# A change to a kernel

A Trainium2 kernel in Tile. Each change is traced through the code before it is run; then its result is given, and at the end why.

## The inputs

From the reference program:

~~~python
D_MODEL = 1024
BATCH = 1
SEQ = 1024
DEPTH = 1
HEAD_DIM = 64
RET_HEADS = 8
DSA_HEADS = 8
RET_WIDTH = RET_HEADS * HEAD_DIM
DSA_WIDTH = DSA_HEADS * HEAD_DIM
MIX_WIDTH = RET_WIDTH + DSA_WIDTH
IDX_HEADS = 8
IDX_DIM = 64
TOPK_MAX = 256
RET_CHUNK = 128
Q_BLOCK = 128
D_FF = 2816
CONV_WIDTH = 3
ROPE_THETA = 10000.0
EPS = 1e-6
IN_SIZES = (RET_WIDTH, RET_WIDTH, RET_WIDTH, RET_WIDTH,
            DSA_WIDTH, HEAD_DIM, HEAD_DIM,
            IDX_HEADS * IDX_DIM, IDX_DIM, IDX_HEADS)
IN_WIDTH = 4 * RET_WIDTH + DSA_WIDTH + 2 * HEAD_DIM + IDX_HEADS * IDX_DIM + IDX_DIM + IDX_HEADS
kernel_name = "hymba_retention_dsa_convglu_sandwich"
_drawn_inputs = setup_inputs
def setup_inputs(seed: int = 0) -> dict:
    key = jax.random.key(seed)
    ks = jax.random.split(key, 11)
    f32 = jnp.float32
    nrm = lambda k, shape, scale: jax.random.normal(k, shape, f32) * scale
    gain = lambda k: 1.0 + 0.02 * jax.random.normal(k, (DEPTH, D_MODEL), f32)
    return {
        "x": jax.random.normal(ks[0], (BATCH, SEQ, D_MODEL), f32),
        "mix_norm_pre": gain(ks[1]),
        "mix_norm_post": gain(ks[2]),
        "w_in": nrm(ks[3], (DEPTH, D_MODEL, IN_WIDTH), D_MODEL ** -0.5),
        "w_out": nrm(ks[4], (DEPTH, MIX_WIDTH, D_MODEL), MIX_WIDTH ** -0.5),
        "ffn_norm_pre": gain(ks[5]),
        "ffn_norm_post": gain(ks[6]),
        "w_up": nrm(ks[7], (DEPTH, D_MODEL, 2 * D_FF), D_MODEL ** -0.5),
        "conv_w": nrm(ks[8], (DEPTH, CONV_WIDTH, 2 * D_FF), CONV_WIDTH ** -0.5),
        "conv_b": nrm(ks[9], (DEPTH, 2 * D_FF), 0.01),
        "w_down": nrm(ks[10], (DEPTH, D_FF, D_MODEL), D_FF ** -0.5),
    }
def setup_inputs(seed=0):
    import zlib
    import numpy as np
    out = dict(_drawn_inputs(seed))
    spreads = {}
    factors = {'mix_norm_post': 3.387, 'ffn_norm_pre': 3.242, 'ffn_norm_post': 4.76, 'conv_b': 6.842}
    for name, (base, spread) in spreads.items():
        noise = np.random.default_rng([zlib.crc32(name.encode()), seed]).standard_normal(out[name].shape)
        drawn = base * np.exp(spread * noise) if base else spread * noise
        out[name] = __import__('jax').numpy.asarray(drawn.astype(out[name].dtype))
    for name, factor in factors.items():
        out[name] = (out[name] * factor).astype(out[name].dtype)
    return out
~~~

## The kernel

This version passes the check below. Parts that the changes do not touch are left out, as marked.

~~~python
import math
from contextlib import ExitStack
import numpy as np
import concourse.bass as bass
import concourse.tile as tile
from concourse import mybir
from concourse._compat import with_exitstack
import concourse._compat as _compat
def _warn_once_fixed(msg, *args, **kwargs):
    kwargs.pop("level", None)
_compat.warn_once_per_call_stack = _warn_once_fixed
_compat.log.warn_once_per_call_stack = _warn_once_fixed
# ... lines 13 to 23 left out
P = 128
S = 1024
D = 1024
T = S // P
K = D // P
HD = 64
FF = 2816
NFT = FF // P
NSTEP = NFT // 2
# ... lines 33 to 36 left out
MISC = 200
# ... lines 38 to 42 left out
def hybrid_layer(ctx: ExitStack, tc: tile.TileContext, io, out):
    nc = tc.nc
    pe, act, dve, pool, sp = nc.tensor, nc.scalar, nc.vector, nc.gpsimd, nc.sync
    glob = ctx.enter_context(tc.tile_pool(name="glob", bufs=1))
    wpool = ctx.enter_context(tc.tile_pool(name="wpool", bufs=NW))
    rpool = ctx.enter_context(tc.tile_pool(name="rpool", bufs=NRAW))
    psb = ctx.enter_context(tc.tile_pool(name="psb", bufs=2, space=PSUM))
    psm = ctx.enter_context(tc.tile_pool(name="psm", bufs=1, space=PSUM))
    pst = ctx.enter_context(tc.tile_pool(name="pst", bufs=2, space=PSUM))
    ctx.enter_context(tc.manual_schedule())
    def big_ps():
        return psb.tile([P, 1024], F32, name="big")
    def mm_ps(i):
        return psm.tile([P, 512], F32, name=("ma", "mb")[i % 2])
    def tr_ps():
        return pst.tile([P, 512], F32, name="tr")
    h_dram = tc.dram_tile([T, P, D], F32, name="h_scratch")
    BIG = glob.tile([P, T, 2, K, P], F32R, name="BIG")
# ... lines 61 to 64 left out
    ss = glob.tile([P, T], F32, name="ss")
    s3 = glob.tile([P, T, 3], F32, name="s3")
    rstd1 = glob.tile([P, T], F32, name="rstd1")
    ajunk = glob.tile([P, S], mybir.dt.uint8, name="ajunk")
# ... lines 69 to 73 left out
    def sumsq(src, acc):
        n = src.shape[-1]
        act.activation(ajunk[:, :n], src, AF.Square, accum_out=acc)
    def split(hi, lo, src, lo_eng):
        act.copy(hi, src)
        lo_eng.tensor_tensor(lo, src, hi.bitcast(F32), op=ALU.subtract)
    def flat(x):
        return x.rearrange("p a b -> p (a b)")
# ... lines 82 to 94 left out
    WM, WO, WF = 0, 6 * K, 8 * K
    wt, wraw = {}, {}
    st_ = {"dma": 0, "split": 0, "free": NW}
    def w_dma():
        while st_["dma"] < min(st_["split"] + NRAW, len(wlist)):
            i = st_["dma"]
            wraw[i] = rpool.tile([P, 512], F32, name="raw")
            sp.dma_start(wraw[i], wlist[i])
            st_["dma"] += 1
    def tick(n=1, eng=None):
        for _ in range(n):
            i = st_["split"]
            if i < min(st_["free"], len(wlist)):
                w = wpool.tile([P, 2, 512], F32R, name="w")
                split(w[:, 0], w[:, 1], wraw.pop(i), eng or pool)
                wt[i] = w
                st_["split"] += 1
            w_dma()
    def w_free(used):
        st_["free"] = max(st_["free"], used + NW)
    def w_need(n):
        while st_["split"] < n:
            assert st_["split"] < st_["free"]
            tick()
    def mm3(ps, lh, ll, rh, rl, start, stop):
# ... lines 120 to 133 stand in the diff
    VV = pa.tile([P, T, 192], F32R, name="VV")
    isc = pa.tile([P, off(T)], F32, name="isc")
    cmask = pa.tile([P, P], F32, name="cmask")
    cbias = pa.tile([P, 2 * P], F32, name="cbias")
# ... lines 138 to 142 left out
    proj_stack = att.enter_context(ExitStack())
    prope = proj_stack.enter_context(tc.tile_pool(name="rope", bufs=1, reuse_waits="tile"))
    ropeC = prope.tile([P, T, HD], F32, name="ropeC")
    ropeS = prope.tile([P, T, HD], F32, name="ropeS")
    def rope(eng, dst, tmp, src, t, h):
        cb = ropeC[:, t, None, :].to_broadcast([P, h, HD])
        sb = ropeS[:, t, None, :].to_broadcast([P, h, HD])
        eng.tensor_tensor(dst, src, cb, op=ALU.mult)
        eng.tensor_tensor(tmp[:, :, 0:32], src[:, :, 32:64], sb[:, :, 0:32], op=ALU.mult)
        eng.tensor_tensor(tmp[:, :, 32:64], src[:, :, 0:32], sb[:, :, 32:64], op=ALU.mult)
        eng.tensor_tensor(dst, dst, tmp, op=ALU.add)
    def head_T(st, qT, g):
        tr = tr_ps()
        for j in range(4):
            pe.transpose(tr[:, j * P:(j + 1) * P], flat(st[:, 4 * g + j]).bitcast(F32), ident)
        act.copy(flat(qT[:, 4 * g:4 * g + 4, :]), tr)
    def dots(big, qT, h, kk, N):
        for c in range(0, N, 512):
            e = min(c + 512, N)
            pe.matmul(big[:, c:e], qT[:, h, :], kk[:, 0, c:e], start=True, stop=False)
            pe.matmul(big[:, c:e], qT[:, h, :], kk[:, 1, c:e], start=False, stop=True)
    with ExitStack() as p1:
        pi = p1.enter_context(tc.tile_pool(name="ik", bufs=1, reuse_waits="tile"))
        ik = pi.tile([P, 2, S], F32R, name="ik")
        with ExitStack() as p0:
            pwm = p0.enter_context(tc.tile_pool(name="wmisc", bufs=1, reuse_waits="tile"))
            px = p0.enter_context(tc.tile_pool(name="xin", bufs=2, reuse_waits="tile"))
            px3 = p0.enter_context(tc.tile_pool(name="xin3", bufs=3, reuse_waits="tile"))
            pw = p0.enter_context(tc.tile_pool(name="miscw", bufs=2, reuse_waits="tile"))
            wm = pwm.tile([P, 2, K, MISC], F32R, name="wm")
            xs = {}
            def x_dma(t):
                xr = px.tile([P, K, P], F32, name="xr")
                sp.dma_start(xr, io["xT"][t].rearrange("p (k n) -> p k n", k=K))
# ... lines 177 to 194 stand in the diff
                mst[t] = (raw, rot)
# ... lines 196 to 205 stand in the diff
            def misc_T(t):
                st = mst.pop(t)
                tr = tr_ps()
                for j in range(4):
                    pe.transpose(tr[:, j * P:(j + 1) * P],
                                 st[:, j // 2, j % 2].rearrange("p a b -> p (a b)").bitcast(F32), ident)
                ts = slice(t * P, (t + 1) * P)
                tv = tr.rearrange("p (a b) -> p a b", a=4)
                act.copy(ik[:, :, ts], tv[:, 0:2])
                dve.tensor_copy(ak[:, :, ts], tv[:, 2:4])
            wr = []
            xs[0] = (px.tile([P, K, P], F32, name="xr"),)
            sp.dma_start(xs[0][0], io["xT"][0].rearrange("p (k n) -> p k n", k=K))
            for hf in range(2):
                wr.append(px3.tile([P, D], F32, name="xt")[:, :4 * MISC].rearrange("p (a b) -> p a b", a=4))
                act.dma_start(wr[hf], io["w_misc"][:, 4 * hf:4 * hf + 4, :])
            xt0 = px3.tile([P, D], F32, name="xt")
            sp.dma_start(xt0, io["x"][0:P, :])
            xs[0] += (xt0,)
            x_dma(1)
# ... lines 226 to 235 stand in the diff
                if t < T:
                    ps = mm_ps(t)
                    for k in range(K):
# ... lines 239 to 247 stand in the diff
                    misc_T(t - 2)
                if t >= 2:
                    tick()
            sp.dma_start(cmask, io["cmask"])
# ... lines 252 to 269 stand in the diff
            big = big_ps()
            dots(big, iqT[t], h, ik, N)
            rl = prl.tile([P, S], F32, name="rl")
            act.activation(rl[:, :N], big[:, :N], AF.Relu)
            if h == 0:
                dve.tensor_scalar(acc, rl[:, :N], iw[:, t, 0:1], None, op0=ALU.mult)
            else:
                dve.scalar_tensor_tensor(acc, rl[:, :N], iw[:, t, h:h + 1], acc, op0=ALU.mult, op1=ALU.add)
# ... lines 278 to 303 stand in the diff
    NU = 4 * T
    blocks = list(range(2, T))
    nb = len(blocks)
    with ExitStack() as p2:
        po = p2.enter_context(tc.tile_pool(name="ro", bufs=1, reuse_waits="tile"))
        junk = po.tile([P, S], mybir.dt.uint8, name="junk")
        ro = po.tile([P, T, 512], F32, name="ro")
# ... lines 311 to 316 stand in the diff
        causT = pr1.tile([P, P], F32, name="causT")
        for n, d in (("zet", zet), ("epsx", epsx), ("gC", gC), ("causT", causT)):
            sp.dma_start(d, io[n])
        qb = pr1.tile([P, 2, P], F32, name="qbd")
        dve.memset(qb, 0.0)
        def count(i, thr, op):
            t = blocks[i]
            N = P * (t + 1)
            dve.tensor_scalar(junk[:, :N], isc[:, off(t):off(t) + N], thr, None, op0=op, op1=ALU.add,
                              accum_out=cnt[:, i:i + 1])
        def search_begin(step):
            if step > 0:
                dve.tensor_scalar(cand[:, :nb], cur[:, :nb], 1 << (31 - step), None, op0=ALU.bitwise_xor)
        def search_count(step, i):
            count(i, 0.0 if step == 0 else cand[:, i:i + 1].bitcast(F32), ALU.is_ge)
        def search_end(step):
            if step == 0:
                dve.tensor_scalar(cur[:, :nb], cnt[:, :nb], float(TOPK), -1.0, op0=ALU.is_lt, op1=ALU.mult)
            else:
                dve.tensor_scalar(upd[:, :nb], cnt[:, :nb], float(TOPK), float(1 << (31 - step)),
                                  op0=ALU.is_ge, op1=ALU.mult)
                dve.tensor_tensor(cur[:, :nb], cur[:, :nb], upd[:, :nb], op=ALU.bitwise_xor)
        ru = {}
        rstate = {}
        def ret_evac(u, ps):
            c, t = divmod(u, T)
# ... lines 343 to 352 stand in the diff
            pool.tensor_tensor(kz, kz, zet[:, 2 * c:2 * c + 2, None].to_broadcast([P, 2, HD]),
                               op=ALU.mult)
            ru[u] = {"v": v, "rot": rot}
        def ret_T(u):
            d = ru[u]
            tr = tr_ps()
            pe.transpose(tr[:, 0:P], flat(d["rot"][:, 0:2, :]), ident)
            pe.transpose(tr[:, P:2 * P], flat(d["rot"][:, 2:4, :]), ident)
            qkT = pr.tile([P, 2, P], F32, name="qkT")
            act.copy(flat(qkT), tr[:, 0:256])
            act.copy(qb[0:64, 0, :], tr[0:64, 0:P])
            act.copy(qb[64:128, 1, :], tr[64:128, 0:P])
            d["qkT"] = qkT
        def ret_S(u):
            d = ru[u]
            sc = tr_ps()
            pe.matmul(sc[:, 0:256], d["qkT"][:, 1, :], flat(qb), start=True, stop=True)
            d["sc"] = sc
        def ret_mask(u):
            d = ru[u]
            sT = pr.tile([P, 2, P], F32, name="sT")
            for j in range(2):
                h = 2 * (u // T) + j
                dve.scalar_tensor_tensor(sT[:, j, :], d["sc"][:, j * P:(j + 1) * P], float(GC[h]) ** -1, causT,
                                         op0=ALU.mult, op1=ALU.mult)
            d["sT"] = sT
        def ret_O(u):
            c, t = divmod(u, T)
# ... lines 381 to 408 stand in the diff
            ru[u]["orr"] = orr
        def ret_N(u):
# ... lines 411 to 419 stand in the diff
            N = P * (t + 1)
            x = isc[:, off(t):off(t) + N]
            thr = cur[:, i:i + 1].bitcast(F32)
            eq = psel.tile([P, S], BF, name="eq")
            count(i, thr, ALU.is_gt)
            dve.tensor_scalar(cnt[:, i:i + 1], cnt[:, i:i + 1], -2.0, 2.0 * TOPK, op0=ALU.mult, op1=ALU.add)
            dve.tensor_scalar(eq[:, :N], x, thr, None, op0=ALU.is_equal)
            pre = psel.tile([P, S], F32, name="pre")
            dve.tensor_tensor_scan(pre[:, :N], eq[:, :N], eq[:, :N], 0.0, ALU.add, ALU.add)
            dve.scalar_tensor_tensor(eq[:, :N], pre[:, :N], cnt[:, i:i + 1], eq[:, :N], op0=ALU.is_le, op1=ALU.mult)
            dve.scalar_tensor_tensor(x, x, thr, eq[:, :N], op0=ALU.is_gt, op1=ALU.add)
            dve.tensor_scalar(x, x, 1.0, 1e30, op0=ALU.subtract, op1=ALU.mult)
# ... lines 432 to 497 stand in the diff
        act.copy(m0[:, t, :], ps)
        sumsq(ps, s3[:, t, 0:1])
    with ExitStack() as p3:
        pq = p3.enter_context(tc.tile_pool(name="aqw", bufs=2, reuse_waits="tile"))
        pp = p3.enter_context(tc.tile_pool(name="pp", bufs=5, reuse_waits="tile"))
        pt = p3.enter_context(tc.tile_pool(name="pt", bufs=2, reuse_waits="tile"))
        ps1 = p3.enter_context(tc.tile_pool(name="sacc", bufs=1, reuse_waits="tile"))
        qTs, units, sacc, sts = {}, [], {}, {}
# ... lines 506 to 515 stand in the diff
            for g in range(2):
                head_T(sts[b], qTs[b], g)
            del sts[b]
        def logits(i, j, d):
# ... lines 520 to 526 left out
            big = big_ps()
            dots(big, qTs[b], h0 + j, ak, N)
            z = pp.tile([P, S], F32, name="z")
            dve.tensor_tensor_reduce(z[:, :N], big[:, :N], bias, -0.125, 3e38, ALU.add, ALU.min,
                                     d["mx"][:, j:j + 1])
            d["z"].append(z)
# ... lines 533 to 560 left out
        def av(i, g, d):
# ... lines 562 to 564 left out
            if g == 0:
                d["av"] = mm_ps(1)
            o = d["av"][:, :n * P]
            for a, kt in enumerate(kts):
                vv = VV[:, kt, lo:lo + P]
                pe.matmul(o, vv, ph[:, a * n * P:(a + 1) * n * P], start=(kt == 0), stop=False)
                pe.matmul(o, vv, pl[:, a * n * P:(a + 1) * n * P], start=False, stop=(kt == b))
        def combine(i, d):
# ... lines 573 to 576 left out
            o = d["av"]
            c0 = (h0 % 4) * P
            a, e = (slice(0, 64), slice(64, 128)) if h0 < 4 else (slice(64, 128), slice(0, 64))
            sv = s[a, c0:c0 + n * P]
# ... lines 581 to 587 stand in the diff
            for _ in range(n):
                if mx_["t"] is None:
# ... lines 590 to 604 stand in the diff
        for i in range(len(units) + 1):
            d = {}
            new = i < len(units)
            if new:
                b, h0, n = units[i]
            ng = 0
            if prev is not None:
# ... lines 612 to 644 left out
            if new:
                norm(i, n - 2 if n == 4 else 1, d)
            AV(3)
            if new and n == 4:
# ... lines 649 to 655 stand in the diff
                    mixq.append(pb)
            if new and h0 + n == 8 and 2 <= b + 1 < T:
                prep_T(b + 1)
            prev = (i, d) if new else None
        mix_piece(100)
    att.close()
    with ExitStack() as p4:
        pm = p4.enter_context(tc.tile_pool(name="mix1", bufs=1, reuse_waits="tile"))
        pw = p4.enter_context(tc.tile_pool(name="mix2", bufs=2, reuse_waits="tile"))
        pn = p4.enter_context(tc.tile_pool(name="mix3", bufs=3, reuse_waits="tile"))
        gp = pm.tile([P, D], F32, name="gp")
        g2 = pm.tile([P, D], F32, name="g2")
        hns, xres = {}, {}
        def x_again(t):
            xres[t] = pw.tile([P, D], F32, name="xr")
# ... lines 671 to 675 left out
        def residual(t, ps):
            sumsq(ps, s3[:, t, 1:2])
            r = pn.tile([P, 2], F32, name="r")
            pool.tensor_tensor(r[:, 0:1], s3[:, t, 0:1], s3[:, t, 1:2], op=ALU.add)
            rsqrt_mean(r[:, 0:1], r[:, 0:1], 1, D)
            hh = pw.tile([P, D], F32, name="hh")
            dve.scalar_tensor_tensor(hh[:, 512:], ps, r[:, 0:1], gp[:, 512:], op0=ALU.mult, op1=ALU.mult)
            dve.scalar_tensor_tensor(hh[:, :512], m0[:, t, :], r[:, 0:1], gp[:, :512], op0=ALU.mult, op1=ALU.mult)
            pool.tensor_tensor(hh, hh, xres.pop(t), op=ALU.add)
            if t + 2 < T:
                x_again(t + 2)
            return r, hh
        def renorm(t, r, hh):
            sumsq(hh, s3[:, t, 2:3])
            act.dma_start(h_dram[t], hh)
            rsqrt_mean(r[:, 1:2], s3[:, t, 2:3], 1, D)
            hn = pn.tile([P, D], F32, name="hn")
            dve.scalar_tensor_tensor(hn, hh, r[:, 1:2], g2, op0=ALU.mult, op1=ALU.mult)
            hns[t] = hn
        def hn_T(t):
            hn = hns.pop(t)
            for g in range(2):
                tr = tr_ps()
                for j in range(4):
                    k = 4 * g + j
                    pe.transpose(tr[:, j * P:(j + 1) * P], hn[:, k * P:(k + 1) * P], ident)
# ... lines 702 to 718 stand in the diff
            for k in range(K):
                w = wt[base + k]
                ts = slice(4 * hf, 4 * hf + 4)
                mm3(big[:, hf * 512:(hf + 1) * 512], w[:, 0, m * P:(m + 1) * P], w[:, 1, m * P:(m + 1) * P],
                    BIG[:, ts, 0, k, :], BIG[:, ts, 1, k, :], k == 0, k == K - 1)
                if last and k > 0:
                    w_free(base + k)
# ... lines 726 to 732 stand in the diff
        hn_T(T - 1)
        for m in range(2):
            up_half(first[m], pos, m, 1, False)
    aqs.close()
    with ExitStack() as p5:
        pacc = p5.enter_context(tc.tile_pool(name="acc", bufs=1, reuse_waits="tile"))
        pg = p5.enter_context(tc.tile_pool(name="glu", bufs=4, reuse_waits="tile"))
        py = p5.enter_context(tc.tile_pool(name="y", bufs=4, reuse_waits="tile"))
# ... lines 741 to 743 left out
        def conv(big, ft):
            y = py.tile([P, S], F32, name="y")
            cp = convp[:, ft, :]
            act.activation(y, big, AF.Identity, bias=cp[:, 3:4], scale=cp[:, 2:3])
# ... lines 748 to 758 stand in the diff
            hres[t] = py.tile([P, D], F32, name="y")
            sp.dma_start(hres[t], h_dram[t])
        def finish(t):
            r = ss2[:, t, 0:1]
            pool.tensor_tensor(r, r, ss2[:, t, 1:2], op=ALU.add)
            rsqrt_mean(r, r, 1, D)
            for c in range(2):
                a = acc[:, t, c * 512:(c + 1) * 512]
# ... lines 767 to 775 stand in the diff
                        gl = glu[2 * s + f]
                        w = wt[base + 2 * f + c]
                        ts = slice(t * P, (t + 1) * P)
                        mm3(ps, gl[:, 0, ts], gl[:, 1, ts], w[:, 0], w[:, 1], f == 0, f == 1)
                    a = acc[:, t, c * 512:(c + 1) * 512]
                    if s == 0:
                        act.copy(a, ps)
                    else:
                        dve.tensor_tensor(a, ps, a, op=ALU.add)
                    if last:
                        sumsq(a, ss2[:, t, c:c + 1])
                    tick()
                if last:
# ... lines 789 to 791 left out
                        h_again(t + 2)
            w_free(base + 4)
            if last:
# ... lines 795 to 822 stand in the diff
        return _C
    f = np.float32
    inv = f(10000.0) ** (-np.arange(0, HD, 2, dtype=f) / f(HD))
    ang = np.arange(S, dtype=f)[:, None] * inv[None, :]
    c, s = np.cos(ang).astype(f), np.sin(ang).astype(f)
    C = np.concatenate([c, c], 1).reshape(T, P, HD).transpose(1, 0, 2)
    Sn = np.concatenate([-s, s], 1).reshape(T, P, HD).transpose(1, 0, 2)
    lg = np.log(1.0 - 2.0 ** (-5.0 - np.arange(8, dtype=np.float64)))
    pos = np.arange(P, dtype=np.float64)[:, None]
    xi = np.exp(lg[None] * (pos + 1.0))
    i = np.arange(P)
    gC = np.exp(lg * P)
    _C.update({
        "ident": np.eye(P, dtype=f), "ropeC": C, "ropeS": Sn,
        "zet": 0.125 * np.exp(lg[None] * (P - 1.0 - pos)),
# ... lines 838 to 846 left out
def kernel(x, mix_norm_pre, mix_norm_post, w_in, w_out, ffn_norm_pre, ffn_norm_post, w_up, conv_w, conv_b, w_down):
# ... lines 848 to 852 left out
    rq, rk, rv, rg, aq, ak, av, iq, ik, iw = [wi[:, a:b] for a, b in zip(o[:-1], o[1:])]
    chunks = [iq]
    for c in range(4):
        sl = slice(c * P, (c + 1) * P)
# ... lines 857 to 890 left out
~~~

## The check

Each version is built for the chip and then run in the instruction-level simulator with its race detector on. The run must end, and the outputs must be finite and agree with the reference within bounds. A version can fail by a data race, a semaphore race, a deadlock, NaN or inf, wrong values, a read of memory that it has not written, or a refusal by the build. The simulator fills memory that was never written with NaN and refuses most reads of bytes that still belong to an earlier tile. Tile gives a tile its slot at its first write; tiles of one tag take their slots in the order in which the code first writes them, while other ready work may be reordered; a deadlock over slots is found when the kernel is built.

## Change 1, to the kernel above

~~~diff
--- before.py
+++ after.py
@@ -120,14 +120,18 @@
         pe.matmul(ps, lh, rh, start=start, stop=False)
         pe.matmul(ps, lh, rl, start=False, stop=False)
         pe.matmul(ps, ll, rh, start=False, stop=stop)
-    def token_rows(ps, t, base, last, k0, k1):
-        w_need(base + k1)
-        for k in range(k0, k1):
-            w = wt[base + k]
-            mm3(ps, BIG[:, t, 0, k, :], BIG[:, t, 1, k, :], w[:, 0], w[:, 1], k == 0, k == K - 1)
-            if last and k > 0:
-                w_free(base + k)
-                tick()
+    def rows(ps, t, base, k):
+        w_need(base + k + 1)
+        w = wt[base + k]
+        mm3(ps, BIG[:, t, 0, k, :], BIG[:, t, 1, k, :], w[:, 0], w[:, 1], k == 0, k == K - 1)
+    def pair_rows(pp, t0, base, k, last):
+        for j in range(2):
+            rows(pp[j], t0 + j, base, k)
+        if last:
+            w_free(base + k + 1)
+    def big_pair():
+        big = big_ps()
+        return big[:, :512], big[:, 512:]
     att = ctx.enter_context(ExitStack())
     pa = att.enter_context(tc.tile_pool(name="att", bufs=1, reuse_waits="tile"))
     ak = pa.tile([P, 2, S], F32R, name="ak")
@@ -177,18 +181,29 @@
                 xt = px3.tile([P, D], F32, name="xt")
                 sp.dma_start(xt, io["x"][t * P:(t + 1) * P, :])
                 xs[t] = (xr, xt)
-            def x_proc(t):
-                xr, xt = xs.pop(t)
+            def x_scale(t):
+                xr = xs[t][0]
                 for hf in range(2):
                     ks = slice(4 * hf, 4 * hf + 4)
                     dve.tensor_tensor(xr[:, ks], xr[:, ks], g1[:, ks, None].to_broadcast([P, 4, P]), op=ALU.mult)
-                    split(BIG[:, t, 0, ks, :], BIG[:, t, 1, ks, :], xr[:, ks], dve)
-                sumsq(xt, ss[:, t:t + 1])
+            def x_hi(t):
+                xr = xs[t][0]
+                for hf in range(2):
+                    ks = slice(4 * hf, 4 * hf + 4)
+                    act.copy(BIG[:, t, 0, ks, :], xr[:, ks])
+            def x_lo(t):
+                xr = xs[t][0]
+                for hf in range(2):
+                    ks = slice(4 * hf, 4 * hf + 4)
+                    dve.tensor_tensor(BIG[:, t, 1, ks, :], xr[:, ks], BIG[:, t, 0, ks, :].bitcast(F32),
+                                      op=ALU.subtract)
+            def x_stat(t):
+                sumsq(xs.pop(t)[1], ss[:, t:t + 1])
                 rsqrt_mean(rstd1[:, t:t + 1], ss[:, t:t + 1], 1, D)
             mst = {}
             def misc_evac(t, ps):
                 raw = pw.tile([P, 256], F32, name="mr")
-                act.mul(raw[:, :MISC], ps[:, :MISC], rstd1[:, t:t + 1])
+                dve.tensor_scalar(raw[:, :MISC], ps[:, :MISC], rstd1[:, t:t + 1], None, op0=ALU.mult)
                 rot = pw.tile([P, 2, HD], F32, name="mrot")
                 tmp = pw.tile([P, 2, HD], F32, name="mtmp")
                 rope(pool, rot, tmp, raw[:, :128].rearrange("p (a b) -> p a b", a=2), t, 2)
@@ -196,10 +211,11 @@
             def misc_split(t):
                 raw, rot = mst[t]
                 st = pw.tile([P, 2, 2, 2, HD], F32R, name="mst")
-                for d in range(2):
-                    split(st[:, :, 0, d, :], st[:, :, 1, d, :], rot, dve)
-                for d in (0, 128):
-                    act.copy(VV[:, t, d:d + 64], raw[:, 128:192])
+                rb = rot[:, :, None, :].to_broadcast([P, 2, 2, HD])
+                act.copy(st[:, :, 0], rb)
+                dve.tensor_tensor(st[:, :, 1], rb, st[:, :, 0].bitcast(F32), op=ALU.subtract)
+                vb = VV[:, t].rearrange("p (a b) -> p a b", a=3)
+                act.copy(vb[:, 0:3:2], raw[:, None, 128:192].to_broadcast([P, 2, HD]))
                 dve.tensor_tensor(VV[:, t, 64:128], raw[:, 128:192], VV[:, t, 0:64].bitcast(F32), op=ALU.subtract)
                 dve.tensor_scalar(iw[:, t, :], raw[:, 192:200], ISW, None, op0=ALU.mult)
                 mst[t] = st
@@ -226,10 +242,17 @@
             sp.dma_start(ropeC, io["ropeC"])
             sp.dma_start(ropeS, io["ropeS"])
             sp.dma_start(ident, io["ident"])
-            split(wm[:, 0, 0:4], wm[:, 1, 0:4], wr[0], pool)
-            x_proc(0)
-            split(wm[:, 0, 4:8], wm[:, 1, 4:8], wr[1], pool)
+            x_scale(0)
+            for hf in range(2):
+                act.copy(wm[:, 0, 4 * hf:4 * hf + 4], wr[hf])
+                pool.tensor_tensor(wm[:, 1, 4 * hf:4 * hf + 4], wr[hf], wm[:, 0, 4 * hf:4 * hf + 4].bitcast(F32),
+                                   op=ALU.subtract)
+                ks = slice(4 * hf, 4 * hf + 4)
+                act.copy(BIG[:, 0, 0, ks, :], xs[0][0][:, ks])
+            x_lo(0)
+            x_stat(0)
             w_dma()
+            x_scale(1)
             for t in range(T + 2):
                 if t + 2 < T:
                     x_dma(t + 2)
@@ -239,9 +262,13 @@
                         mm3(ps[:, :MISC], BIG[:, t, 0, k, :], BIG[:, t, 1, k, :], wm[:, 0, k], wm[:, 1, k],
                             k == 0, k == K - 1)
                 if t + 1 < T:
-                    x_proc(t + 1)
+                    x_hi(t + 1)
+                    x_lo(t + 1)
+                    x_stat(t + 1)
                 if 0 <= t - 1 < T:
                     misc_split(t - 1)
+                if t + 2 < T:
+                    x_scale(t + 2)
                 if t < T:
                     misc_evac(t, ps)
                 if 0 <= t - 2:
@@ -252,18 +279,21 @@
             sp.dma_start(cbias, io["cbias"])
         pw = p1.enter_context(tc.tile_pool(name="iqw", bufs=2, reuse_waits="tile"))
         prl = p1.enter_context(tc.tile_pool(name="relu", bufs=3, reuse_waits="tile"))
-        iqT = {}
+        iqT, ist = {}, {}
         def iq_evac(t, ps):
             raw = pw.tile([P, 8, HD], F32, name="pr")
             act.mul(flat(raw), ps, rstd1[:, t:t + 1])
             rot = pw.tile([P, 8, HD], F32, name="rot")
             tmp = pw.tile([P, 8, HD], F32, name="tmp")
-            rope(pool, rot, tmp, raw, t, 8)
-            return rot
-        def iq_split(rot):
+            rope(dve, rot, tmp, raw, t, 8)
             st = pw.tile([P, 8, 2, HD], F32R, name="st")
             split(st[:, :, 0, :], st[:, :, 1, :], rot, dve)
-            return st
+            ist[t] = st
+        def iq_T(t):
+            iqT[t] = pw.tile([P, 8, P], F32R, name="qT")
+            st = ist.pop(t)
+            for g in range(2):
+                head_T(st, iqT[t], g)
         def iscore_head(t, h):
             N = P * (t + 1)
             acc = isc[:, off(t):off(t) + N]
@@ -278,26 +308,30 @@
             if h == 7:
                 dg = isc[:, off(t) + N - P:off(t) + N]
                 dve.tensor_tensor(dg, dg, cmask, op=ALU.min)
-        ist = {}
-        for t in range(2, T + 2):
-            if t < T:
-                ps = mm_ps(t)
+        head_start = None
+        for t0 in range(2, T + 4, 2):
+            if t0 < T:
+                pp = mm_ps(0), mm_ps(1)
+            elif t0 == T:
+                pp = head_start = mm_ps(0), mm_ps(1)
             for k in range(K):
-                if t < T:
-                    token_rows(ps, t, WM, t == T - 1, k, k + 1)
-                if t - 2 in iqT:
-                    iscore_head(t - 2, k)
-                if t - 1 in ist:
-                    if k == 5:
-                        ist[t - 1] = iq_split(ist[t - 1])
-                        iqT[t - 1] = pw.tile([P, 8, P], F32R, name="qT")
-                    if k >= 6:
-                        head_T(ist[t - 1], iqT[t - 1], k - 6)
-                if t < T and k % 2:
+                if t0 < T:
+                    pair_rows(pp, t0, WM, k, t0 == T - 2)
+                elif t0 == T:
+                    pair_rows(pp, 0, WM + K, k, False)
+                if t0 > 2 and t0 - 2 < T and k in (3, 5):
+                    iq_T(t0 - 2 + (k > 3))
+                if k < 4 and t0 - 3 in iqT:
+                    iscore_head(t0 - 3, 2 * k)
+                    iscore_head(t0 - 3, 2 * k + 1)
+                if k >= 4 and t0 - 2 in iqT:
+                    iscore_head(t0 - 2, 2 * k - 8)
+                    iscore_head(t0 - 2, 2 * k - 7)
+                if k in (2, 4, 6, 7):
                     tick()
-            if t < T:
-                ist[t] = iq_evac(t, ps)
-        w_free(WM + K)
+            if t0 < T:
+                iq_evac(t0, pp[0])
+                iq_evac(t0 + 1, pp[1])
     aqs = ctx.enter_context(ExitStack())
     paq = aqs.enter_context(tc.tile_pool(name="aq", bufs=1, side="right", reuse_waits="tile"))
     aq = paq.tile([P, T, 512], F32, name="aq")
@@ -311,6 +345,7 @@
         p2r = p2.enter_context(ExitStack())
         pr1 = p2r.enter_context(tc.tile_pool(name="ret1", bufs=1, reuse_waits="tile"))
         pr = p2r.enter_context(tc.tile_pool(name="ret", bufs=2, reuse_waits="tile"))
+        pr4 = p2r.enter_context(tc.tile_pool(name="ret4", bufs=4, reuse_waits="tile"))
         zet = pr1.tile([P, 8], F32, name="zet")
         epsx = pr1.tile([P, 8], F32, name="epsx")
         gC = pr1.tile([P, 4], F32, name="gC")
@@ -343,10 +378,10 @@
             rs = rstd1[:, t:t + 1]
             qk = pr1.tile([P, 4, HD], F32, name="qk")
             act.mul(flat(qk), ps[:, 0:256], rs)
-            v = pr.tile([P, 2, HD], F32, name="v")
+            v = pr4.tile([P, 2, HD], F32, name="v")
             act.mul(flat(v), ps[:, 256:384], rs)
             act.activation(ro[:, t, 2 * c * HD:(2 * c + 2) * HD], ps[:, 384:512], AF.Silu, scale=rs)
-            rot = pr.tile([P, 4, HD], F32, name="rrot")
+            rot = pr4.tile([P, 4, HD], F32, name="rrot")
             tmp = pr1.tile([P, 4, HD], F32, name="rtmp")
             rope(pool, rot, tmp, qk, t, 4)
             kz = rot[:, 2:4, :]
@@ -381,28 +416,29 @@
             d = ru[u]
             v, kz = d["v"], d["rot"][:, 2:4, :]
             if t == 0:
-                rstate["R"] = pr.tile([P, P], F32, name="R")
+                rstate["R"] = pr1.tile([P, P], F32, name="R")
                 dve.memset(rstate["R"], 0.0)
             R = rstate["R"]
-            big = d["big"] = big_ps()
-            pe.matmul(big[:, 0:P], d["qkT"][:, 0, :], R, start=True, stop=False)
+            o = d["o"] = mm_ps(0)
+            pe.matmul(o[:, 0:P], d["qkT"][:, 0, :], R, start=True, stop=False)
             for j in range(2):
-                pe.matmul(big[:, j * HD:(j + 1) * HD], d["sT"][:, j, :], v[:, j, :], start=False, stop=(j == 1))
+                pe.matmul(o[:, j * HD:(j + 1) * HD], d["sT"][:, j, :], v[:, j, :], start=False, stop=(j == 1))
             if t < T - 1:
-                pe.matmul(big[:, 512:512 + P], flat(kz), flat(v), start=True, stop=True)
+                d["s"] = mm_ps(1)
+                pe.matmul(d["s"][:, 0:P], flat(kz), flat(v), start=True, stop=True)
             osq = pr.tile([P, 2], F32, name="osq")
             for j in range(2):
-                act.activation(ajunk[:, :HD], big[:, j * HD:(j + 1) * HD], AF.Square, scale=0.125,
+                act.activation(ajunk[:, :HD], o[:, j * HD:(j + 1) * HD], AF.Square, scale=0.125,
                                accum_out=osq[:, j:j + 1])
             d["osq"] = osq
         def ret_R(u):
             c, t = divmod(u, T)
             if t < T - 1:
-                R, big = rstate["R"], ru[u]["big"]
+                R, s = rstate["R"], ru[u]["s"]
                 for j in range(2):
                     sl = slice(j * HD, (j + 1) * HD)
                     dve.scalar_tensor_tensor(R[sl, sl], R[sl, sl], gC[sl, c:c + 1],
-                                             big[sl, 512 + j * HD:512 + (j + 1) * HD], op0=ALU.mult, op1=ALU.add)
+                                             s[sl, sl], op0=ALU.mult, op1=ALU.add)
             orr = pr.tile([P, 2], F32, name="orr")
             pool.tensor_tensor(orr, ru[u]["osq"], epsx[:, 2 * c:2 * c + 2], op=ALU.add)
             pool.tensor_tensor(orr, orr, nhalf[:, :2], op=ALU.pow)
@@ -411,9 +447,9 @@
             c, t = divmod(u, T)
             d = ru.pop(u)
             o = ro[:, t, 2 * c * HD:(2 * c + 2) * HD]
-            on = pr.tile([P, 2, HD], F32, name="on")
+            on = pr1.tile([P, 2, HD], F32, name="on")
             for j in range(2):
-                act.mul(on[:, j], d["big"][:, j * HD:(j + 1) * HD], d["orr"][:, j:j + 1])
+                act.mul(on[:, j], d["o"][:, j * HD:(j + 1) * HD], d["orr"][:, j:j + 1])
             pool.tensor_tensor(o, o, flat(on), op=ALU.mult)
         def select(i):
             t = blocks[i]
@@ -432,66 +468,96 @@
         def aq_evac(t, ps):
             raw = po.tile([P, 8, HD], F32, name="aqr")
             act.mul(flat(raw), ps, rstd1[:, t:t + 1])
-            tmp = po.tile([P, 8, HD], F32, name="aqt")
-            rope(pool, aq[:, t, :].rearrange("p (a b) -> p a b", a=8), tmp, raw, t, 8)
+            tmp = po.tile([P, 4, HD], F32, name="aqt")
+            dst = aq[:, t, :].rearrange("p (a b) -> p a b", a=8)
+            for g in (0, 4):
+                rope(pool, dst[:, g:g + 4], tmp, raw[:, g:g + 4], t, 4)
         def ret_out(t):
             tr = tr_ps()
             for j in range(4):
                 pe.transpose(tr[:, j * P:(j + 1) * P], ro[:, t, j * P:(j + 1) * P], ident)
             split(flat(BIG[:, t, 0, 0:4, :]), flat(BIG[:, t, 1, 0:4, :]), tr, dve)
         psel = None
-        for u in range(NU + T + 1):
-            if u == NU + 2:
+        NP = NU // 2
+        for i in range(NP + T // 2 + 1):
+            if i == NP + 2:
                 p2r.close()
                 psel = p2.enter_context(tc.tile_pool(name="sel", bufs=1, reuse_waits="tile"))
-            live = u < NU + T
+            ret, live = i < NP, i < NP + T // 2
+            c, t0 = divmod(2 * i, T)
+            base = WM + K + c * K
             if live:
-                ps = mm_ps(u)
-                base, t = (WM + K + (u // T) * K, u % T) if u < NU else (WM + 5 * K, u - NU)
-            def piece(a, b):
-                if live:
-                    token_rows(ps, t, base, t == T - 1, a, b)
-            two, one = 0 <= u - 2 < NU, 0 <= u - 1 < NU
-            srch = u < NU
-            if srch:
-                search_begin(u)
-                search_count(u, 0)
-                search_count(u, 1)
-            piece(0, 2)
+                pp = head_start if i == 0 else big_pair()
+            A2, A = 2 * i - 4, 2 * i - 2
+            two, one = 0 <= A2 < NU, 0 <= A < NU
+            def piece(k):
+                if live and i > 0:
+                    pair_rows(pp, t0, base, k, t0 == T - 2)
+            def counts(step, *ix):
+                if ret:
+                    for x in ix:
+                        search_count(step, x)
+            s0, s1 = 2 * i, 2 * i + 1
+            piece(0)
+            if ret:
+                search_begin(s0)
+            counts(s0, 0, 1)
             if two:
-                ret_O(u - 2)
-                ret_R(u - 2)
-            if srch:
-                search_count(u, 2)
+                ret_O(A2)
+            piece(1)
+            counts(s0, 2)
+            if two:
+                ret_R(A2)
+            piece(2)
             tick()
-            piece(2, 5)
+            counts(s0, 3)
+            if two:
+                ret_O(A2 + 1)
+                ret_N(A2)
+            piece(3)
+            counts(s0, 4)
+            if two:
+                ret_R(A2 + 1)
             if one:
-                ret_T(u - 1)
+                ret_T(A)
+            piece(4)
+            tick()
+            counts(s0, 5)
+            if ret:
+                search_end(s0)
+                search_begin(s1)
+            if one:
+                ret_S(A)
+                ret_mask(A)
             if two:
-                ret_N(u - 2)
-            if srch:
-                search_count(u, 3)
-                search_count(u, 4)
-            piece(5, 7)
+                ret_N(A2 + 1)
+            counts(s1, 0, 1)
+            piece(5)
             if one:
-                ret_S(u - 1)
-                ret_mask(u - 1)
-            if u > NU + 2:
-                for tt in ([0, 1] if u == NU + 3 else []) + [u - 1 - NU]:
-                    ret_out(tt)
-            if srch:
-                search_count(u, 5)
-                search_end(u)
-            piece(7, 8)
+                ret_T(A + 1)
+            if i > NP:
+                ret_out(2 * (i - NP) - 2)
+            piece(6)
             tick()
-            if u < NU:
-                ret_evac(u, ps)
+            counts(s1, 2, 3)
+            if one:
+                ret_S(A + 1)
+                ret_mask(A + 1)
+            if i > NP:
+                ret_out(2 * (i - NP) - 1)
+            piece(7)
+            tick()
+            counts(s1, 4, 5)
+            if ret:
+                search_end(s1)
+                ret_evac(2 * i, pp[0])
+                ret_evac(2 * i + 1, pp[1])
             elif live:
-                aq_evac(t, ps)
-            if t == T - 1:
-                w_free(base + K)
-            if psel is not None and u - NU - 2 < nb:
-                select(u - NU - 2)
+                aq_evac(t0, pp[0])
+                aq_evac(t0 + 1, pp[1])
+            if psel is not None:
+                for x in range(3 * (i - NP - 2), min(3 * (i - NP - 1), nb)):
+                    select(x)
     proj_stack.close()
     m0 = aq
     def mix0_done(t, ps):
@@ -506,10 +572,10 @@
         for b in range(T):
             n = 4 if b < 2 else 2
             units += [(b, h0, n) for h0 in range(0, 8, n)]
-        def prep_split(b):
+        def prep_split(b, eng):
             st = pp.tile([P, S], F32, name="z")
             st = st.bitcast(F32R).rearrange("p (a c d) -> p a c d", a=8, c=2)
-            split(st[:, :, 0, :], st[:, :, 1, :], aq[:, b, :].rearrange("p (a c) -> p a c", a=8), pool)
+            split(st[:, :, 0, :], st[:, :, 1, :], aq[:, b, :].rearrange("p (a c) -> p a c", a=8), eng)
             sts[b] = st
         def prep_T(b):
             qTs[b] = pq.tile([P, 8, P], F32R, name="aqT")
@@ -581,7 +647,7 @@
             act.copy(sv, o[e, :n * P])
             dve.tensor_tensor(sv, o[a, :n * P], sv, op=ALU.add)
             if h0 + n == 8:
-                split(flat(BIG[:, b, 0, 4:8, :]), flat(BIG[:, b, 1, 4:8, :]), s, pool)
+                split(flat(BIG[:, b, 0, 4:8, :]), flat(BIG[:, b, 1, 4:8, :]), s, dve if b == T - 1 else pool)
         mixq = []
         mx_ = {"t": None, "k": 0}
         def mix_piece(n):
@@ -590,15 +656,18 @@
                     if not mixq:
                         return
                     mx_["t"], mx_["k"] = mixq.pop(0), 0
-                    mx_["ps"] = mm_ps(0)
+                    mx_["ps"] = mm_ps(0 if mx_["t"] < T - 1 else 1)
                 k, t = mx_["k"], mx_["t"]
-                token_rows(mx_["ps"], t, WO, t == T - 1, k, k + 1)
+                rows(mx_["ps"], t, WO, k)
+                if t == T - 1:
+                    w_free(WO + k + 1)
+                    tick()
                 mx_["k"] += 1
                 if mx_["k"] == K:
                     mix0_done(t, mx_["ps"])
                     mx_["t"] = None
-        prep_split(0)
-        prep_split(1)
+        prep_split(0, dve)
+        prep_split(1, dve)
         prep_T(0)
         prep_T(1)
         prev = None
@@ -649,7 +718,7 @@
                 expo(i, 3, d)
                 norm(i, 3, d)
             if new and h0 == (4 if n == 4 else 2) and 2 <= b + 1 < T:
-                prep_split(b + 1)
+                prep_split(b + 1, pool)
             if prev is not None:
                 combine(pi_, pd)
                 if ph0 + pn == 8:
@@ -702,17 +771,25 @@
                 split(flat(BIG[:, t, 0, 4 * g:4 * g + 4, :]), flat(BIG[:, t, 1, 4 * g:4 * g + 4, :]), tr, dve)
         x_again(1)
         rr = {}
-        for t in range(T):
-            ps = mm_ps(t)
-            token_rows(ps, t, WO + K, t == T - 1, 0, 4)
-            if t >= 1:
-                renorm(t - 1, *rr.pop(t - 1))
-            if t >= 2:
-                hn_T(t - 2)
-            token_rows(ps, t, WO + K, t == T - 1, 4, 8)
-            tick()
-            rr[t] = residual(t, ps)
-        w_free(WO + 2 * K)
+        for i in range(T // 2 + 1):
+            t0 = 2 * i
+            live = t0 < T
+            if live:
+                pp = big_pair()
+                for k in range(K):
+                    pair_rows(pp, t0, WO + K, k, t0 == T - 2)
+                    if k == 1 and t0 - 3 in hns:
+                        hn_T(t0 - 3)
+                    if k == 3 and i > 0:
+                        renorm(t0 - 2, *rr.pop(t0 - 2))
+                    if k == 5 and i > 0:
+                        renorm(t0 - 1, *rr.pop(t0 - 1))
+                    if k == 6 and i > 0:
+                        hn_T(t0 - 2)
+                    if k in (2, 4, 6, 7):
+                        tick(1, dve if k == 4 else pool)
+                for j in range(2):
+                    rr[t0 + j] = residual(t0 + j, pp[j])
         pos = WF
         def up_half(big, base, m, hf, last):
             w_need(base + K)
@@ -726,7 +803,9 @@
                 if k % 2:
                     tick()
         first = [big_ps(), big_ps()]
+        hn_T(T - 3)
         up_half(first[0], pos, 0, 0, False)
+        renorm(T - 2, *rr.pop(T - 2))
         renorm(T - 1, *rr.pop(T - 1))
         hn_T(T - 2)
         up_half(first[1], pos, 1, 0, False)
@@ -748,11 +827,11 @@
             dve.scalar_tensor_tensor(y[:, 1:], big[:, :S - 1], cp[:, 1:2], y[:, 1:], op0=ALU.mult, op1=ALU.add)
             dve.scalar_tensor_tensor(y[:, 2:], big[:, :S - 2], cp[:, 0:1], y[:, 2:], op0=ALU.mult, op1=ALU.add)
             return y
-        def gate(yg, yu, ft):
-            act.activation(yg, yg, AF.Silu)
+        def gate(yg, yu):
             dve.tensor_tensor(yg, yg, yu, op=ALU.mult)
+        def gate_split(yg, ft):
             gl = pg.tile([P, 2, S], F32R, name="gl")
-            split(gl[:, 0, :], gl[:, 1, :], yg, dve)
+            split(gl[:, 0, :], gl[:, 1, :], yg, pool)
             glu[ft] = gl
         hres = {}
         def h_again(t):
@@ -767,9 +846,11 @@
                 dve.scalar_tensor_tensor(a, a, r, gfb[:, c * 512:(c + 1) * 512], op0=ALU.mult, op1=ALU.mult)
                 (dve if t == T - 1 and c else pool).tensor_tensor(a, a, hres[t][:, c * 512:(c + 1) * 512], op=ALU.add)
                 sp.dma_start(out[t * P:(t + 1) * P, c * 512:(c + 1) * 512], a)
-        def down(s, base, last):
+        def down(s, base, last, work):
             w_need(base + 4)
             for t in range(T):
+                if work and t >= 1:
+                    work.pop(0)()
                 for c in range(2):
                     ps = mm_ps(t) if c == 0 else tr_ps()
                     for f in range(2):
@@ -795,28 +876,37 @@
                 finish(T - 1)
         for s in range(NSTEP):
             base = pos
+            work = []
             for pair in range(2):
                 if s == 0 and pair == 0:
                     bigs = first
+                    yg = conv(bigs[0], 0)
                 else:
-                    bigs = [big_ps(), big_ps()]
-                    for hf in range(2):
-                        up_half(bigs[0], base, 2 * pair, hf, False)
-                    for hf in range(2):
-                        up_half(bigs[1], base, 2 * pair + 1, hf, pair == 1 and hf == 1)
-                yg = conv(bigs[0], 4 * s + 2 * pair)
+                    bigs = []
+                    for m in range(2):
+                        bigs.append(big_ps())
+                        for hf in range(2):
+                            up_half(bigs[m], base, 2 * pair + m, hf, pair == 1 and m == 1 and hf == 1)
+                            if work:
+                                work.pop(0)()
+                        if m == 0:
+                            yg = conv(bigs[0], 4 * s + 2 * pair)
+                act.activation(yg, yg, AF.Silu)
                 yu = conv(bigs[1], 4 * s + 2 * pair + 1)
-                gate(yg, yu, 2 * s + pair)
+                work += [lambda yg=yg, yu=yu: gate(yg, yu),
+                         lambda yg=yg, ft=2 * s + pair: gate_split(yg, ft)]
             w_free(base + K)
             pos += K
             if s > 0:
-                down(s - 1, pos, False)
+                down(s - 1, pos, False, work)
                 pos += 4
+            while work:
+                work.pop(0)()
         gfb = py.tile([P, D], F32, name="y")
         sp.dma_start(gfb, io["gffn"].partition_broadcast(P))
         h_again(0)
         h_again(1)
-        down(NSTEP - 1, pos, True)
+        down(NSTEP - 1, pos, True, [])
 _C = {}
 def _consts():
     if _C:
~~~

### Trace

1. Hunks, in order.
- `rows`/`pair_rows`/`big_pair` replace `token_rows`: `wt` slots, and one `big` tile split into two 512-column halves.
- Input stage: `x_proc` becomes `x_scale`/`x_hi`/`x_lo`/`x_stat`; `misc_evac` moves to DVE; the `misc_split` copies are merged.
- Index queries: token pairs on `ma`/`mb`, `head_start` carried over, `iq_T`, two heads per k.
- Retention: new pool `ret4`; `v` and `rrot` move there, `R` and `on` to `ret1`. The output moves from `big` to `mm_ps(0)`, the state update to `mm_ps(1)`.
- The p2 loop works on pairs of units, with interleaved counts.
- p3: `prep_split` takes an engine; `mix_piece` uses `mm_ps(1)` for the last t.
- p4: paired output projection. p5: gate work deferred through `work`.

2. Input stage. Does `x_scale(t + 2)` touch an `xr` that is not loaded? `x_dma(t + 2)` opens the same trip. With two `xr` slots, xr(2) takes xr(0)'s slot, whose readers `x_hi(0)`, `x_lo(0)` come before the loop. For t=5, x_scale(7) is the last; at t=6 the guard fails. `xs.pop` happens in `x_stat`, after `x_lo`. Order holds.

3. `xt` has three slots: wr[0], wr[1], xt0. `x_dma(1)` writes a fourth before the code reads wr[0]. The SP DMA must therefore wait for `act.copy(wm[:, 0, ...], wr[hf])` and the pool subtract, which are written later but on other queues. ACT's `wr[0]` copy needs only wr[0], loaded by `act.dma_start`, so the wait resolves. This shows the rule at work: a new tile's first write waits for every reader of the old tile, later-written readers included. It is harmless when neither those readers nor the work ahead of them on their engines waits, directly or through other engines, for the new tile or for work behind its first write.

4. Broadcast operands: `rb` [P,2,2,64] against `st[:, :, 0]`, which is [P,2,2,64]. `vb[:, 0:3:2]` picks blocks 0 and 2 of 192 columns, the former d=0 and d=128. Shapes agree.

5. Index loop, t0 = 2,4,6,8,10. At t0=4: iq_T(2) at k=3, iq_T(3) at k=5, heads of token 2 at k=4..7. At t0=6: token 3 heads at k=0..3; iq_T(4) at k=3 takes token 2's `qT` slot, which is finished; iq_T(5) at k=5 takes token 3's slot, finished at k=3. At t0=8: iq_T(6), iq_T(7), plus `pair_rows(pp, 0, WM + K, ...)`. At t0=10: token 7 heads at k<4, nothing else. `ist` keeps two `st` tiles and both are popped before the next pair. Closed.

6. `head_start` holds `ma` and `mb` from t0=8 until `ret_evac(0, pp[0])`, `ret_evac(1, pp[1])` at i=0. The next `mm_ps` is in `ret_O`, first reached at i=2, where `A2 = 0`. No clash there.

7. Retention at i=2: A2=0, two is true. Lines in order:
 - `ret_O(A2)`: `o = d["o"] = mm_ps(0)`, tile o0 in `ma`; `d["s"] = mm_ps(1)`, tile s0 in `mb`; ACT `AF.Square` reads o0.
 - `ret_R(A2)`: DVE reads s0; `orr` for unit 0.
 - `ret_O(A2 + 1)`: `mm_ps(0)` again, tile o1; `mm_ps(1)` again, tile s1.
 - `ret_N(A2)`: `act.mul(on[:, j], d["o"][:, j * HD:(j + 1) * HD], ...)` reads o0.
 For s1: s0's readers are in `ret_R(0)`, already written, so that handover is fine. Is o1's?

8. `mm_ps` draws from `psm`, made with `bufs=1`, name `("ma", "mb")[i % 2]`; index 0 always gives `ma`. o0 and o1 share one slot. The first write of o1 is the PE matmul `pe.matmul(o[:, 0:P], d["qkT"][:, 0, :], R, ...)` in `ret_O(1)`. It needs o0 released, and o0's last readers are the two `act.mul` of `ret_N(0)`.

9. Does anything keep those `act.mul` from running first? On ACT the written order is: Squares of unit 1 (`act.activation(ajunk[:, :HD], o[...], AF.Square, ...)`, reading o1), then `act.mul` of unit 0. The Trainium skill's PSUM page says the ScalarE queue is strict FIFO. The cycle:
 - `act.mul` (unit 0) stands behind Square (unit 1) on ACT;
 - Square (unit 1) waits for the PE matmuls into o1;
 - the matmul into o1 waits for o0's slot, hence for `act.mul` (unit 0).
 Could the schedule lift `act.mul` ahead? `tc.manual_schedule()` is entered at the top, so the written order per engine stands. The old code avoided this: output in `big_ps()`, with two slots, and ret_N(u-2) before the next unit's ret_O. In the new loop only `ret_N(A2 + 1)` precedes the next ret_O in time, since the next A2 belongs to trip i+1.

10. If the reader were not awaited, it would instead be a read of reclaimed bytes; step 3 shows that such readers are awaited, so this becomes a wait cycle.

11. Remaining places. `big_pair` in p2: one `big` per trip, evacuated at the trip's end, two slots. `tr` for `ret_S` is read by `ret_mask` directly after. `v` and `rrot`: four slots; units 2i-4..2i-1 are live, and units 2i and 2i+1 are written at the trip's end after ret_N of 2i-4 and 2i-3. `R` in one slot: unit 7's ret_O is its last reader, before unit 8's memset. `on` in one slot: the pool multiply reads it before the next ACT write.

12. p3: the last `mix_piece` takes `mb`, shared with `d["av"]`. Token 7 enters `mixq` after its last `combine`, so `av` has been read. p4: hn_T(0) at i=1, hn_T(3) at i=3 k=1, hn_T(5) after the loop, then 6 and 7; each hn is made earlier by `renorm`. p5: `work` pops gate before gate_split, and `while work` drains before `down(NSTEP - 1, pos, True, [])`; at most four `y` and four `gl` are live. `NW` is left out, so the weight ring's exact headroom is not formed; a next group of 8 needs NW of at least 8.

13. Ranking. The `ma` cycle at i=2 is certain under the written ACT order and is met when slots are resolved at build; the other places closed. The one doubt is whether the builder would move the ready `act.mul` forward. Forecast: a deadlock over the single `ma` slot between `ret_O(1)` and `ret_N(0)`.

Verdict before the run: it deadlocks (chance of passing: 9 in 100).

### Result

The version deadlocked.

~~~text
DeadlockException: Deadlock detected!
Tile raw_1806 (needed by I-1807, InstDMACopy from kernel.py::102) is waiting for a slot of tag 'raw' (without tag= or offset=, a tile's tag is its name) of pool 'rpool' (bufs=3); all of that tag's slots are held by raw_1270, raw_1332, raw_1360.
Tile ma_1653 (needed by I-1654, InstMatmult from kernel.py::423) is waiting for a slot of tag 'ma' (without tag= or offset=, a tile's tag is its name) of pool 'psm' (bufs=1); all of that tag's slots are held by ma_1625.
If the tiles on a line above must be live at the same time, raise bufs= for their tag or give some of them another tag.
  line 977, in kernel: with tile.TileContext(nc) as tc:
~~~

## Trying a fix

Steps 7 to 9 found it: `ma_1653`, needed by I-1654 at line 423, is o1 of `ret_O(A2 + 1)`; `ma_1625` is o0, awaiting `ret_N(A2)`. `raw_1806` is likely stalled behind that cycle. The repair must write o0's last readers before o1's first write.

~~~diff
--- before.py
+++ after.py
@@ -513,6 +513,6 @@
             counts(s0, 3)
             if two:
+                ret_N(A2)
                 ret_O(A2 + 1)
-                ret_N(A2)
             piece(3)
             counts(s0, 4)
~~~

`ret_N(A2)` needs only `orr` from `ret_R(A2)`, already written, so both `act.mul` now precede unit A2 + 1's Squares on ACT and `ma` is handed over. `mb` was already read in `ret_R(A2)`, and `ret_N(A2 + 1)` precedes the next trip's `ret_O`. No tile or space is added. The remaining risk is a later fault hidden by this one, in the paired output projection, the deferred gates or the left-out weight ring; their printed orders close, so a pass is likely. Chance of passing: 84 in 100.

The patched version passed the check.

The run confirms that writing `ret_N(A2)` before `ret_O(A2 + 1)` cures the deadlock, and that no later fault hid behind it in this check; the patched version was not run on a chip. The order that the repair was said to need is not the only way out: another slot or tag for the second unit's output would also break this wait, though the tiles of `psb`, `psm` and `pst` already take all eight PSUM banks. The rest of the change is kept, though the run proves no hunk alone, and the `raw` reading stays likely.

## Why change 1 failed

A tag with one slot hands it over only when the old tile's last reader is done, so that reader must not stand, on its own engine, behind work that needs the new tile. The slot count comes from `psm`'s `bufs=1`, the written order per engine from `tc.manual_schedule()`, and that the ScalarE queue is strict FIFO from the Trainium skill's PSUM page. Before the change, `big_ps()` gave two slots, and `ret_N(u - 2)` was written before the next unit's `ret_O`.

On a chip. The build stops while the instructions are being ordered, so no program exists and nothing reaches a chip.

The trace in hindsight. Steps 7 to 9 decided it. The result confirms the wait on `ma` and settles the doubt in step 13 whether the builder would lift `act.mul` ahead: it did not. The patched version, which only swaps two calls, passes.

Step 2 names `x_hi(0)` as a reader, but it is never called; the inline `act.copy(BIG[:, 0, 0, ks, :], xs[0][0][:, ks])` before the loop is that reader, so the step's conclusion stands. Step 5's "nothing else" at t0=10 leaves out the `tick()` calls, which no guard on `t0` skips; the verdict does not turn on them.

Step 12 left the headroom of `NW` open because that value is not printed; the patched version's pass shows no deadlock there. Step 9 took `tc.manual_schedule()` to fix the order from its name. The trace did not foresee the stalled `raw` tile.

To carry over. When a loop is regrouped, check for each tag whose slots are all held that the old tile's remaining readers do not stand, on their own engines, behind work that waits for the new tile. Writing those readers before the new tile's first write is one way; a different tag or another slot is another. A reader written later is harmless when neither it nor the work ahead of it on its own engine waits, directly or through other engines, for the new tile or for work behind its first write, as in step 3.
